# A change to a kernel

A Trainium2 kernel in raw Bass. Each change is traced through the code before it is run; then its result is given, and at the end why.

## The inputs

From the reference program:

~~~python
D_MODEL = 1024
BATCH = 1
SEQ = 1024
DEPTH = 1
CHUNK = 64
N_META = 16
EPS = 1e-6
POOL_GROUPS = 4
POOL_WINDOWS = (2, 4, 8, 16)
POOL_WIDTH = D_MODEL // 4
POOL_GDIM = POOL_WIDTH // POOL_GROUPS
CONV_WIDTH = D_MODEL // 4
CONV_KSIZE = 31
FOX_HEADS = 8
FOX_HEAD_DIM = 64
FOX_WIDTH = FOX_HEADS * FOX_HEAD_DIM
Q_BLOCK = 128
N_BRANCH = 3
IN_SPLITS = (POOL_WIDTH, CONV_WIDTH, CONV_WIDTH, FOX_WIDTH, FOX_WIDTH, FOX_WIDTH, FOX_HEADS, N_BRANCH * D_MODEL)
N_IN = sum(IN_SPLITS)
N_GROUPS = 4
EXPERTS_PER_GROUP = 4
N_EXPERTS = N_GROUPS * EXPERTS_PER_GROUP
TOP_K = 2
EXPERT_HIDDEN = D_MODEL // 4
MAX_STREAM_OFFSET = 4096
D_RNN = D_MODEL
LRU_BLOCK_W = 256
LRU_BLOCKS = D_RNN // LRU_BLOCK_W
CONV_W = 4
LRU_C = 8.0
MLA_HEADS = 16
V_HEAD = D_MODEL // MLA_HEADS
QK_NOPE = 64
QK_ROPE = 32
QK_HEAD = QK_NOPE + QK_ROPE
Q_LORA = 768
KV_LORA = 256
ROPE_THETA = 10000.0
N_BRANCH_2 = 2
IN_SPLITS_2 = (D_RNN, D_RNN, Q_LORA, KV_LORA, QK_ROPE, N_BRANCH_2 * D_MODEL)
def setup_inputs(seed=0):
    out = dict(first_inputs(seed))
    for name, value in second_inputs(seed + 1).items():
        if name != "x":
            out[name + "_2"] = value
    return out
def setup_inputs(seed=0):
    import zlib
    import numpy as np
    out = dict(_drawn_inputs(seed))
    spreads = {}
    factors = {'router_g_b': 3.791,
     'router_e_b': 6.258,
     'lru_ba_2': 54.642,
     'lru_bx_2': 33.655,
     'q_a_g_2': 4.033,
     'kv_a_g_2': 3.708,
     'q_norm_g_2': 4.871,
     'k_norm_g_2': 4.809,
     'router_group_b_2': 17.303,
     'router_expert_b_2': 13.926}
    for name, (base, spread) in spreads.items():
        noise = np.random.default_rng([zlib.crc32(name.encode()), seed]).standard_normal(out[name].shape)
        drawn = base * np.exp(spread * noise) if base else spread * noise
        out[name] = __import__('jax').numpy.asarray(drawn.astype(out[name].dtype))
    for name, factor in factors.items():
        out[name] = (out[name] * factor).astype(out[name].dtype)
    return out
~~~

## The kernel

This version passes the check below. Parts that the changes do not touch are left out, as marked.

~~~python
from contextlib import ExitStack, contextmanager
import concourse.bass as bass
from concourse import mybir
F32 = mybir.dt.float32
F32R = mybir.dt.float32r
BF16 = mybir.dt.bfloat16
I32 = mybir.dt.int32
U32 = mybir.dt.uint32
ALU = mybir.AluOpType
ACT = mybir.ActivationFunctionType
AX = mybir.AxisListType
P = 128
D = 1024
KD = D // P
S = 1024
NT = S // P
META = 16
BANK = 512
HALVES = [(0, BANK), (BANK, S)]
# ... lines 20 to 24 left out
H1, DH = 8, 64
T1 = S + META
AT_A, AT_BV, AT_Q, AT_K, AT_BG = 0, 2, 4, 8, 12
# ... lines 28 to 38 left out
ONE_ROW = 96
class Steps:
    def __init__(self, eng, sem):
        self.eng, self.sem, self.total, self.base, self.n = eng, sem, 0, 0, 0
# ... lines 43 to 46 left out
    def enter(self, i, per):
        self.base, self.n = i * per + self.total, 0
    def leave(self, passes, per):
        assert self.n == per, (self.n, per)
        self.total += passes * per
        self.base, self.n = self.total, 0
class Stage:
    def __init__(self, nc, name, ctx):
        self.nc, self.name, self.ctx, self.sems = nc, name, ctx, []
    def sb(self, name, shape, dt=F32):
        return self.ctx.enter_context(self.nc.sbuf_tensor(f"{self.name}_{name}", shape, dt))
    def ps(self, name, shape=(P, BANK), dt=F32):
        return self.ctx.enter_context(self.nc.psum_tensor(f"{self.name}_{name}", list(shape), dt))
    def banks(self, name, n):
        return [self.ps(f"{name}{i}") for i in range(n)]
    def sem(self, name):
        s = self.nc.alloc_semaphore(f"{self.name}_{name}")
        self.sems.append(s)
        return s
    def sem_n(self, name, n=2):
        return [self.sem(f"{name}{i}") for i in range(n)]
# ... lines 68 to 70 left out
        st = Stage(nc, name, ctx)
# ... lines 72 to 77 left out
        last = pe.matmul(out, lhsT, rhs, start=(n == 0), stop=(n == len(pairs) - 1))
# ... lines 79 to 87 left out
def split(eng, own, raw, high, low, step=False):
# ... lines 89 to 97 left out
def constants(nc, st0, rows):
    ident = st0.sb("ident", [P, P])
# ... lines 100 to 116 left out
    with stage(nc, "const") as st:
# ... lines 118 to 120 left out
        s_rows = st.sem("rows_loaded")
# ... lines 122 to 124 left out
        with nc.Block() as block:
            @block.vector
            def _(dve):
# ... lines 128 to 140 left out
                g, at, _ = where["qk_g"]
# ... lines 142 to 172 left out
    for name, (g, at, n) in where.items():
        out[name] = cols[g][:, at:at + n]
    g, at, _ = where["qk_g"]
    out["qk_g"] = cols[g][:, at:at + 2]
    g, at, n = where["latent_g"]
    assert where["kv_a_g"][:2] == (g, at + n) and where["k_g"][:2] == (where["qk_g"][0], where["qk_g"][1] + 1)
    out["latent_g"] = cols[g][:, at:at + (QL + KVL) // P]
    return dict(ident=ident, identb=identb, ones=ones, zeros=zeros,
                causal=(causal_qk, causal_kq), chunk=(chunk_qk, chunk_kq)), out
def norm_to_features(nc, cst, name, load, g_row, uT, first, prefetch):
    n = len(load)
    R = 4
    with stage(nc, name) as st:
# ... lines 186 to 188 left out
        ss = st.sb("sums", [P, n])
        ms = st.sb("mean", [P, n])
        root = st.sb("root", [P, n])
        inv = st.sb("inverse", [P, n])
        turn = [st.banks(f"turn{q}_", 2) for q in range(2)]
        s_g = st.sem("gain_loaded")
        s_pre = st.sem("prefetched")
        s_x = st.sem_n("x_loaded", R)
        s_sum = st.sem("sums_ready")
        s_mean = st.sem("mean_ready")
        s_root = st.sem("root_ready")
        s_inv = st.sem("inverse_ready")
# ... lines 201 to 204 left out
        with nc.Block() as block:
# ... lines 206 to 218 left out
            def halves(t):
                rows = load[t][1]
                at = first + sum(r for _, r in load[:t])
                for h in range(2):
                    src = turn[t % 2][h][:].rearrange("p (c t) -> p c t", c=4)[:, :, 0:rows]
# ... lines 224 to 246 left out
            def _(dve):
# ... lines 248 to 253 left out
                for t in range(n + 1):
                    if t < n:
                        rows = load[t][1]
                        at = slice(t, t + 1)
# ... lines 258 to 284 left out
def project_features(nc, name, w, c0, runs, uT, pieces, out, spill=(), along=None):
    src = chunked(w)
    npc = len(pieces)
    share = [(npc + 1) // 2, npc // 2]
    with stage(nc, name) as st:
        raw = [st.sb(f"raw{p}", [P, KD, P]) for p in range(2)]
# ... lines 291 to 304 left out
        with nc.Block() as block:
            @block.sync
            def _(sp):
                def load(i, f, o):
                    for p in range(2):
                        at = f * P + (c0 + P * p)
# ... lines 311 to 349 left out
            def copy_out(eng, e):
                for p in range(2):
                    eng.sem_inc(s_free[e][p], share[e])
                def copies(i, f, o):
                    for p in range(2):
                        for n in range(e, npc, 2):
                            a, b = pieces[n]
                            eng.wait_ge(s_acc[p], npc * i + n + 2)
                            dst = out[:, bass.ds(o + p, 1), a:b].rearrange("p a t -> p (a t)")
                            if e:
                                ins = eng.copy(dst, acc[p][n][:, 0:b - a])
                            else:
                                ins = eng.tensor_copy(dst, acc[p][n][:, 0:b - a])
                            ins.then_inc(s_free[e][p], 1)
                passes(eng, copies)
# ... lines 365 to 376 left out
def forget_sums(raw, bias, uT, neg_f):
    def along(st):
# ... lines 379 to 387 left out
        s_out = st.sem("sums_stored")
# ... lines 389 to 422 left out
def mixers_and_projections(nc, cst, col, pool_w, w_in, runs, uT, pT, v):
    src = chunked(w_in)
# ... lines 425 to 429 left out
    with stage(nc, "mixers") as st:
# ... lines 431 to 438 left out
        raw = [st.sb(f"raw{p}", [P, KD, P]) for p in range(2)]
# ... lines 440 to 451 left out
        s_v = st.sem("v_ready")
# ... lines 453 to 475 left out
        with nc.Block() as block:
            @block.sync
            def _(sp):
# ... lines 479 to 482 left out
                def load(i, f, o, _):
                    for p in range(2):
                        at = f * P + P * p
                        sp.wait_ge(s_w, 2 * i + p + 1)
                        sp.dma_start(raw[p][:], src[:, :, bass.ds(at, P)]).then_inc(s_raw[p], 16)
                passes(sp, load)
                for c in range(VC):
                    sp.wait_ge(s_w, QK + c + 1)
                    sp.dma_start(raw[c % 2][:], src[:, :, C_V1 + c * P:C_V1 + (c + 1) * P]).then_inc(s_raw[c % 2], 16)
            @block.gpsimd
            def _(pool):
                own = Steps(pool, st.sem("pool_step"))
                pool.sem_inc(s_w, 2)
                def split_weights(i, f, o, _):
                    own.enter(i, 4)
# ... lines 498 to 501 left out
                own.leave(passes(pool, split_weights), 4)
# ... lines 503 to 508 left out
            def _(act):
                for c in range(NCH):
                    act.activation(pT[:, AT_BG + c, :], pT[:, AT_BG + c, :], ACT.Sigmoid).then_inc(s_sig, 1)
                act.sem_inc(s_free, NPC)
                def copies(i, f, o, factor):
                    for p in range(2):
                        for n, (a, b) in enumerate(PIECES1):
                            act.wait_ge(s_acc, NPC * (2 * i + p) + n + 1 + 2 * NPC)
                            dst = pT[:, bass.ds(o + p, 1), a:b].rearrange("p c t -> p (c t)")
                            act.activation(dst, acc[n][:, 0:b - a], ACT.Copy, scale=factor).then_inc(s_free, 1)
                passes(act, copies)
                def norm_step(c):
                    if c == 1:
                        for k in range(NCH):
                            for h, (a, b) in enumerate(HALVES):
                                act.wait_ge(s_cent, 2 * k + h + 1)
                                act.activation(sq[:, k, a:b], y[:, k, a:b], ACT.Square).then_inc(s_sq, 1)
                    if c == 2:
                        for h, (a, b) in enumerate(HALVES):
# ... lines 528 to 535 left out
                for c in range(VC + 1):
                    if c < VC:
                        for n, (a, b) in enumerate(PIECES1):
# ... lines 539 to 541 left out
                            act.copy(vT[c % 2][:, a:b], acc[n][:, 0:b - a]).then_inc(s_free, 1)
                    if c:
                        for n, (t, m, rows) in enumerate(groups):
                            act.wait_ge(s_turn, len(groups) * (c - 1) + n + 1)
                            act.copy(v[0:rows, t:t + m, (c - 1) * P:c * P],
                                     turned[n][0:rows, 0:m * P].rearrange("p (t d) -> p t d", t=m)).then_inc(s_v, 1)
                    norm_step(c)
            @block.vector
            def _(dve):
# ... lines 551 to 554 left out
                for c in range(NCH):
# ... lines 556 to 561 left out
                    for half, s in enumerate((s2, s4)):
                        r = slice(GD * half, GD * half + GD)
                        last = dve.scalar_tensor_tensor(
                            out=diff[r, c, :], in0=s[r, META:T1], scalar=1.0 / WINDOWS[2 * c + half],
                            in1=x[r, META:T1], op0=ALU.mult, op1=ALU.subtract)
# ... lines 567 to 571 left out
                dve.sem_inc(s_glu, 1)
                for j in range(TAPS):
                    for c in range(NCH):
                        w = col["conv_w"][:, NCH * j + c:NCH * j + c + 1]
                        x = glu[:, c, j:j + S]
                        if j == 0:
                            ins = dve.tensor_scalar(y[:, c, :], x, w, col["conv_b"][:, c:c + 1], ALU.mult, ALU.add)
                        else:
                            dve.wait_ge(s_y, NCH * (j - 1) + c + 1)
                            ins = dve.scalar_tensor_tensor(out=y[:, c, :], in0=x, scalar=w, in1=y[:, c, :],
                                                           op0=ALU.mult, op1=ALU.add)
                        ins.then_inc(s_y, 1)
                for c in range(NCH):
                    for h, (a, b) in enumerate(HALVES):
# ... lines 586 to 589 left out
                for c in range(NCH):
                    for h, (a, b) in enumerate(HALVES):
                        dve.tensor_tensor(y[:, c, a:b], y[:, c, a:b], ps[0][h][:], ALU.subtract).then_inc(s_cent, 1)
                for h, (a, b) in enumerate(HALVES):
                    dve.wait_ge(s_var, h + 1)
                    dve.tensor_scalar(rt[:, a:b], ps[0][h][:], EPS, None, ALU.add).then_inc(s_eps, 1)
                for h, (a, b) in enumerate(HALVES):
                    dve.wait_ge(s_root, h + 1)
                    dve.reciprocal(rt[:, a:b], rt[:, a:b]).then_inc(s_eps, 1)
# ... lines 599 to 602 left out
            def _(pe):
                pe.sem_inc(s_acc, 2 * NPC)
# ... lines 605 to 614 left out
                for k in range(NCH):
                    pe.wait_ge(s_diff, 2 * k + 2)
                    for h, (a, b) in enumerate(HALVES):
                        pe.matmul(ps[k][h][:], pw[:, k, :], diff[:, k, a:b], start=True, stop=True).then_inc(s_pool, 1)
                def norm_step(c):
                    if c == 1:
# ... lines 621 to 623 left out
                        for h, (a, b) in enumerate(HALVES):
                            products(pe, ps[0][h][:], [(mean_w[:], y[:, k, a:b]) for k in range(NCH)]).then_inc(s_mean, 1)
                    if c == 2:
                        for h, (a, b) in enumerate(HALVES):
                            pe.wait_ge(s_sq, NCH + h + 1)
                            pe.wait_ge(s_cent, NCH + h + 1)
                            products(pe, ps[0][h][:], [(mean_w[:], sq[:, k, a:b]) for k in range(NCH)]).then_inc(s_var, 1)
                for c in range(VC + 1):
                    if c < VC:
                        pe.wait_ge(s_w, QK + c + 3)
                        for n, (a, b) in enumerate(PIECES1):
                            pe.wait_ge(s_free, NPC * (QK + c) + n + 1)
                            split_products(pe, acc[n][:, 0:b - a],
                                           [([w[:, k, :] for w in wb[c % 2]], [u[:, k, a:b] for u in uT])
                                            for k in range(KD)]).then_inc(s_acc, 1)
                    if c:
                        pe.wait_ge(s_free, NPC * (QK + c + 1))
                        if c == 1:
                            pe.wait_ge(s_ev, 2 * NCH)
                        for n, (t, m, rows) in enumerate(groups):
                            if c > 1:
                                pe.wait_ge(s_v, len(groups) * (c - 2) + n + 1)
                            for q in range(m):
                                last = pe.transpose(turned[n][0:rows, q * P:(q + 1) * P],
                                                    vT[(c - 1) % 2][:, (t + q) * P:(t + q) * P + rows], cst["ident"][:])
                            last.then_inc(s_turn, 1)
                    norm_step(c)
def attention(nc, cst, name, heads, off, dq, masks, load_head, loads, v, oT, bias_row, prefetch=None):
# ... lines 652 to 659 stand in the diff
    for i in range(NT):
        end = off + P * (i + 1)
        maxima += [(i, n, a, min(b, end)) for n, (a, b) in enumerate(zip(cuts, cuts[1:])) if a < end]
    units = []
    for n, (a, b) in enumerate(HALVES):
        for t in range(NK):
            d0 = P * t - off
            if d0 < b:
# ... lines 668 to 694 stand in the diff
        s_row = st.sem_n("max_row_loaded")
        s_v = st.sem_n("v_copied")
        s_mx = st.sem("max_scores_ready")
        s_mxfree = st.sem("max_bank_free")
        s_nm = st.sem("neg_max_ready")
        s_nmt = st.sem("neg_max_turned")
        s_rows = st.sem("neg_rows_ready")
# ... lines 702 to 786 stand in the diff
                        ins = pe.matmul(out[0:rows, c0 - a:c1 - a], cst["identb"][:, 0:rows],
# ... lines 788 to 905 stand in the diff
    starts = [sum(kk[:b]) for b in range(NB)]
    NU = 2 * NB
    CREDIT = 2 * NU
    with stage(nc, "merge1") as st:
        raw = [st.sb(f"raw{q}", [P, KD, P]) for q in range(2)]
        wg = [[st.sb(f"wg_{n}{b}", [P, KD, P], F32R) for n in ("high", "low")] for b in range(NB)]
        wy = [st.sb(f"wy{p}", [P, sum(kk), P]) for p in range(2)]
        sg = [st.sb(f"gate{b}", [P, BANK]) for b in range(NB)]
        pr = [st.sb(f"gated{b}", [P, BANK]) for b in range(NB)]
        ps_g, ps_y = st.banks("gates", NB), st.banks("branch", NB)
        s_raw = st.sem_n("gate_w_loaded")
        s_w = st.sem_n("branch_w_loaded")
        s_go = st.sem("may_load")
        s_split = st.sem("gate_w_split")
        s_gy = st.sem("unit_ready")
        s_sg = st.sem("gate_ready")
        s_done = st.sem("unit_used")
        with nc.Block() as block:
            @block.sync
            def _(sp):
                gsrc = w_in[:, C_G1:C_G1 + NB * D].rearrange("(c p) (b n) -> b p c n", p=P, b=NB)
                with sp.Fori(0, KD // 2) as i:
                    for p in range(2):
                        m = P * (2 * i + p)
                        for b in range(NB):
                            u = NB * p + b
                            sp.wait_ge(s_split, 2 * NB * i + u + 1)
                            sp.dma_start(raw[u % 2][:], gsrc[b, :, :, bass.ds(m, P)]).then_inc(s_raw[u % 2], 16)
                            if b == 0:
                                sp.wait_ge(s_gy, NU * (2 * i + p + 1))
                                sp.sem_inc(s_go, 1)
                                for n in range(NB):
                                    sp.dma_start(wy[p][:, starts[n]:starts[n] + kk[n], :],
                                                 chunked(outs[n])[:, :, bass.ds(m, P)]).then_inc(s_w[p], 16)
            @block.gpsimd
            def _(pool):
                own = Steps(pool, st.sem("pool_step"))
                pool.sem_inc(s_split, 2)
                with pool.Fori(0, KD // 2) as i:
                    own.enter(i, 2 * 2 * NB)
                    for p in range(2):
                        for b in range(NB):
                            u = NB * p + b
                            pool.wait_ge(s_raw[u % 2], 16 * NB * i + 16 * (u // 2) + 16)
                            pool.wait_ge(s_gy, NU * (2 * i + p + 1) + NB + b + 1)
                            split(pool, own, raw[u % 2][:], wg[b][0][:], wg[b][1][:], True).then_inc(s_split, 1)
                own.leave(KD // 2, 2 * 2 * NB)
            @block.tensor
            def _(pe):
                pe.sem_inc(s_gy, CREDIT)
                with pe.Fori(0, KD // 2) as i:
                    for p in range(2):
                        for h, (a, z) in enumerate(HALVES):
                            for b, (of, n) in enumerate(branch):
                                pe.wait_ge(s_done, NU * (2 * i + p) + NB * h + b + 1)
# ... lines 961 to 969 left out
            def _(act):
                with act.Fori(0, KD // 2) as i:
                    for p in range(2):
                        for u in range(NU):
                            act.wait_ge(s_gy, NU * (2 * i + p) + u + 1 + CREDIT)
                            act.activation(sg[u % NB][:], ps_g[u % NB][:], ACT.Sigmoid).then_inc(s_sg, 1)
            @block.vector
            def _(dve):
                own = Steps(dve, st.sem("dve_step"))
                dve.sem_inc(s_done, NB)
                per = 2 * 2 * (NB - 1)
                with dve.Fori(0, KD // 2) as i:
                    own.enter(i, per)
                    for p in range(2):
                        for h, (a, z) in enumerate(HALVES):
                            dst = mergedT[:, bass.ds(2 * i + p, 1), a:z].rearrange("p c t -> p (c t)")
                            for b in range(NB):
                                g = NU * (2 * i + p) + NB * h + b
                                dve.wait_ge(s_sg, g + 1)
                                dve.tensor_tensor(pr[b][:], ps_y[b][:], sg[b][:], ALU.mult).then_inc(s_done, 1)
                                dve.wait_ge(s_done, g + 1 + NB)
                                if b:
                                    own(dve.tensor_tensor(dst if b == NB - 1 else pr[0][:], pr[0][:], pr[b][:],
                                                          ALU.add))
                own.leave(KD // 2, per)
def output_and_router(nc, cst, name, mergedT, w_o, resid, g_row, routers, biases, h_out, v_out, logits):
    NL = NG + routers[1].shape[1]
    R_X = 4
    with stage(nc, name) as st:
        raw = [st.sb(f"raw{q}", [P, D]) for q in range(2)]
# ... lines 1000 to 1008 left out
        ss, ms, rt, inv = (st.sb(n, [P, NT]) for n in ("sums", "mean", "root", "inverse"))
# ... lines 1010 to 1012 left out
        s_raw = st.sem_n("w_loaded")
# ... lines 1014 to 1017 left out
        s_x = st.sem_n("resid_loaded", R_X)
# ... lines 1019 to 1023 left out
        s_inv = st.sem("inverse_ready")
        s_v = st.sem("v_ready")
# ... lines 1026 to 1029 left out
        s_sv = st.sem_n("v_stored")
        s_sh = st.sem_n("h_stored", R_X)
        with nc.Block() as block:
            @block.sync
            def _(sp):
# ... lines 1035 to 1040 left out
                with nc.allow_non_contiguous_dma(reason="router columns"):
                    sp.dma_start(wr[:, :, 0:NG], chunked(routers[0])).then_inc(s_r, 16)
                    sp.dma_start(wr[:, :, NG:], chunked(routers[1])).then_inc(s_r, 16)
                    sp.dma_start(br[:, 0:NG], biases[0].to_broadcast((P, NG))).then_inc(s_r, 16)
                    sp.dma_start(br[:, NG:], biases[1].to_broadcast((P, NL - NG))).then_inc(s_r, 16)
                    sp.dma_start(g[:], g_row.to_broadcast((P, D))).then_inc(s_r, 16)
                for t in range(NT):
                    sp.wait_ge(s_h, 2 * t + 2)
                    sp.dma_start(h_out[t * P:(t + 1) * P, :], x[:, t % R_X, :]).then_inc(s_sh[t % R_X], 16)
                    sp.wait_ge(s_v, t + 1)
# ... lines 1051 to 1060 left out
            def _(pe):
                def project_first():
                    pe.wait_ge(s_m, 2)
                    for k in range(KD):
                        pe.wait_ge(s_w, k + 1)
                        for t in range(2):
                            for h, (a, b) in enumerate(HALVES):
# ... lines 1068 to 1074 left out
                def project(t):
                    pe.wait_ge(s_m, t + 1)
                    for h, (a, b) in enumerate(HALVES):
# ... lines 1078 to 1169 left out
def route_tokens(nc, cst, name, experts, logits, r):
    E, EG, NB = experts, experts // NG, block_count(experts)
    BIG = 1e30
    with stage(nc, name) as st:
# ... lines 1174 to 1183 left out
        count, nb, ends = (st.sb(n, [P, E]) for n in ("count", "nb", "ends"))
# ... lines 1185 to 1192 left out
        s_exp = st.sem("exponent")
# ... lines 1194 to 1304 left out
def run_experts(nc, cst, name, experts, w1, w3, w2, v_d, y_d, r):
    NB = block_count(experts)
    KH = HID // P
    HK = KD // 2
    with stage(nc, name) as st:
        shape = [[P, 2, HK, HID], [P, 2, HK, HID], [P, KH, D]]
        raw, hi, lo = ([[st.sb(f"w{n}{j}_{p}", shape[j], dt) for j in range(3)] for p in range(2)]
# ... lines 1312 to 1322 left out
        s_hi = [st.sem(f"w{j}_high_ready") for j in range(3)]
        s_lo = [st.sem(f"w{j}_low_ready") for j in range(3)]
# ... lines 1325 to 1346 left out
        with nc.Block() as block:
# ... lines 1348 to 1512 left out
            def _(dve):
# ... lines 1514 to 1517 left out
                def rest_of_rows(i, p):
                    for h in range(2):
                        dve.wait_ge(s_xh, 2 * (2 * i + p) + h + 1)
                        at = [t[:, HK * h:HK * (h + 1), :].rearrange("p c t -> p (c t)") for t in xT[p]]
# ... lines 1522 to 1556 left out
def combine(nc, name, r, h_d, y_d, g_row, out_d):
    with stage(nc, name) as st:
# ... lines 1559 to 1562 left out
        ss, ms, rt, inv = (st.sb(n, [P, NT]) for n in ("sums", "mean", "root", "inverse"))
# ... lines 1564 to 1566 left out
        s_sum = st.sem("summed")
        s_ss, s_ms, s_rt, s_inv, s_out = (st.sem(n) for n in ("sum_ready", "mean_ready", "root_ready",
                                                             "inverse_ready", "out_ready"))
# ... lines 1570 to 1619 left out
def recurrent_branch(nc, cst, col, w_in, wa, wx, uT, mergedT, scratch):
# ... lines 1621 to 1623 left out
    CW = 4
# ... lines 1625 to 1631 left out
    src = chunked(w_in)
    with stage(nc, "rnn") as st:
        raw = [st.sb(f"raw{j}", [P, KD, P]) for j in range(2)]
# ... lines 1635 to 1657 left out
        with nc.Block() as block:
# ... lines 1659 to 1743 left out
            def _(dve):
                own = Steps(dve, st.sem("dve_step"))
                TT, TS, STT = dve.tensor_tensor, dve.tensor_scalar, dve.scalar_tensor_tensor
# ... lines 1747 to 1810 left out
def rotations_and_rotated_key(cst, raw, pos_i, g, tables, uT, kpe):
# ... lines 1812 to 1818 left out
    def along(st):
# ... lines 1820 to 1850 left out
        def vector(dve):
            own = Steps(dve, s_step)
            TT, TS, STT = dve.tensor_tensor, dve.tensor_scalar, dve.scalar_tensor_tensor
# ... lines 1854 to 1878 left out
def queries_keys_values(nc, cst, col, w_uq, w_ukv, lat, inv_l, kpe, tables, q_d, k_d, v):
    NQ, NKV = QL // P, KVL // P
    half = ROPE // 2
    QU, KU = H2 * QKH // BANK, H2 * (QKN + VH) // BANK
    NU = QU + KU
# ... lines 1884 to 1890 left out
        ss, ms, rt, iv = ([st.sb(f"{n}{i}", [P, H2]) for i in range(2)] for n in ("sums", "mean", "root", "inverse"))
# ... lines 1892 to 1907 left out
        s_out = st.sem("out_ready")
# ... lines 1909 to 2064 left out
def first_block(nc, cst, col, a, x2_d):
# ... lines 2066 to 2070 left out
    with stage(nc, "block1") as st:
        logits = st.sb("logits", [P, NT, NG + NE1])
        with ExitStack() as inner:
            def sb(name, shape, dt=F32):
                return inner.enter_context(nc.sbuf_tensor(name, shape, dt))
# ... lines 2076 to 2091 left out
            def load_head(sp, p, j, q_aug, k_aug, sem):
                rows = slice(DH * p, DH * p + DH)
                sp.dma_start(q_aug[0:DH, :], pT[rows, bass.ds(AT_Q + j, 1), META:T1].rearrange("p c t -> p (c t)")).then_inc(sem, 16)
                sp.dma_start(k_aug[0:DH, :], pT[rows, bass.ds(AT_K + j, 1), :].rearrange("p c t -> p (c t)")).then_inc(sem, 16)
                sp.dma_start(k_aug[DH:DH + 1, :], negf_d[bass.ds(2 * j + p, 1), :]).then_inc(sem, 16)
# ... lines 2097 to 2108 left out
def second_block(nc, cst, col, a, x_d, out):
# ... lines 2110 to 2115 left out
    with stage(nc, "block2") as st:
        logits = st.sb("logits", [P, NT, NG + NE2])
        mem = ExitStack()
        oT = lat = mem.enter_context(nc.sbuf_tensor("latents_then_oT2", [P, KD, S], F32))
        v_mem = ExitStack()
        v = v_mem.enter_context(nc.sbuf_tensor("v2_tokens", [P, NT, H2 * VH], F32))
        with ExitStack() as latent_mem:
            def sb(name, shape, dt=F32):
                return latent_mem.enter_context(nc.sbuf_tensor(name, shape, dt))
# ... lines 2125 to 2145 left out
            def load_head(sp, p, j, q_aug, k_aug, sem):
                for dst, src in ((q_aug, q_d), (k_aug, k_d)):
                    sp.dma_start(dst[0:QKH, :], src[bass.ds(2 * j + p, 1)].rearrange("a r s -> (a r) s")).then_inc(sem, 16)
# ... lines 2149 to 2167 left out
    rows = [(n, row_of(ap, ap.shape[0] // P), ap.shape[0] // P, P) for n, ap in vectors]
# ... lines 2169 to 2172 left out
        cst, col = constants(nc, st, rows)
# ... lines 2174 to 2187 left out
~~~

## The check

Each version is built for the chip and then run in the instruction-level simulator with its race detector on. The run must end, and the outputs must be finite and agree with the reference within bounds. A version can fail by a data race, a semaphore race, a deadlock, NaN or inf, wrong values, a read of memory that it has not written, or a refusal by the build. The simulator fills memory that was never written with NaN and refuses most reads of bytes that still belong to an earlier tile.

## Change 1, to the kernel above

~~~diff
--- before.py
+++ after.py
@@ -652,8 +652,8 @@
     mask_qk, mask_kq = masks
     T = S + off
     NK = -(-T // P)
-    k_max = dq + bias_row
-    k_all = ONE_ROW + 1
+    one_row = dq + bias_row
+    k_all = one_row + 1
     cuts = [0] + [c for c in (off + P * (BANK // P - (1 if off else 0)),
                               off + P * (2 * (BANK // P) - (1 if off else 0))) if c < T] + [T]
     maxima = []
@@ -668,27 +668,31 @@
                 units.append((n, t, max(a, d0), (max(a, d0), min(b, d0 + P)) if d0 + P > a else None))
     NM, NU = len(maxima), len(units)
     NPC = len(cuts) - 1
-    R_M, R_P = 2, 4
-    R_S = 3 if NU % 3 == 0 else 2
-    PER_UNIT, FIRST = 2, 1
-    TURN_AT = FIRST + -(-NM // PER_UNIT) + 1
-    assert NM % R_M == 0 and NU % R_S == 0 and 2 * NU % R_P == 0 and TURN_AT < NU
+    ends = [[u for u in range(NU) if units[u][0] == n][-1] for n in range(2)]
+    R_M, R_S, R_P, R_H = 2, 3, 2 if off else 3, 3
+    PER_UNIT, FIRST = 2, 2
+    TURN_AT = FIRST + -(-NM // PER_UNIT)
+    HIGH_AT = 7
+    INV1_AT, OUT1_AT, INV0_AT = 3, NM // 2 + 2, NM - 2
+    assert TURN_AT < NU - 1 and ends[0] + 2 < NU
+    inv_d = nc.dram_tensor(f"{name}_inverse", (2, 2, BANK), F32).ap()
     with stage(nc, name) as st:
-        raw = [st.sb("q", [k_all, S]), st.sb("k", [k_all, T])]
-        hi = [[st.sb(f"{n}_hi{p}", [k_all, w], F32R) for p in range(2)] for n, w in (("q", S), ("k", T))]
-        lo = [[st.sb(f"{n}_lo{p}", [k_all, w], F32R) for p in range(2)] for n, w in (("q", S), ("k", T))]
-        v_aug = [st.sb(f"v{p}", [P, NK, P]) for p in range(2)]
+        raw = [[st.sb(f"{n}{p}", [k_all, w]) for n, w in (("q", S), ("k", T))] for p in range(2)]
+        hi = [[st.sb(f"{n}_hi{p}", [k_all, w], F32R) for n, w in (("q", S), ("k", T))] for p in range(R_H)]
+        lo = [[st.sb(f"{n}_lo{p}", [k_all, w], F32R) for n, w in (("q", S), ("k", T))] for p in range(2)]
+        v_aug = [st.sb(f"v{p}", [P, NK, DH + 1]) for p in range(2)]
         probs = [st.sb(f"probs{r}", [P, BANK]) for r in range(R_P)]
         pm = st.sb("piece_max", [P, NT, NPC])
         nm = [st.sb(f"neg_max{p}", [P, NT]) for p in range(2)]
         nm_rows = [st.sb(f"neg_rows{p}", [NT, P], F32R) for p in range(2)]
-        inv = st.sb("inverse", [DH, BANK])
+        un = [st.sb(f"unscaled{n}", [DH + 1, BANK]) for n in range(2)]
+        sums = [st.sb(f"sums{n}", [P, BANK // P]) for n in range(2)]
         ps_m = st.banks("max", R_M)
         ps_s = st.banks("scores", R_S)
         ps_o = st.banks("out", 2)
         ps_t = st.ps("turned")
         s_init = st.sem("initialised")
-        s_load = st.sem("head_loaded")
+        s_load = st.sem_n("head_loaded")
         s_pre = st.sem("prefetched")
         s_hi = st.sem("high_ready")
         s_lo = st.sem("low_ready")
@@ -702,85 +706,116 @@
         s_sc = st.sem("scores_ready")
         s_exp = st.sem("probs_ready")
         s_pv = st.sem("probs_used")
-        s_outfree = st.sem_n("out_bank_free")
+        s_un = st.sem("out_copied")
+        s_sum = st.sem_n("sums_loaded")
+        s_inv = st.sem("sums_inverted")
+        s_keep = st.sem("inverse_stored")
+        s_wide = st.sem_n("inverse_spread")
+        s_out = st.sem("out_ready")
+        def out_slot(h, n):
+            r = DH * (h % 2)
+            return oT[r:r + DH, h // 2, HALVES[n][0]:HALVES[n][1]]
         with nc.Block() as block:
             @block.sync
             def _(sp):
+                def row_of_maxima(h):
+                    sp.wait_ge(s_rows, h + 1)
+                    sp.dma_start(hi[h % R_H][0][one_row:one_row + 1, :].bitcast(F32),
+                                 nm_rows[h % 2][:].bitcast(F32)).then_inc(s_row[h % 2], 16)
+                def inverse_of(h, n):
+                    k = 2 * h + n + 1
+                    keep = inv_d[h % 2, n]
+                    sp.wait_ge(s_un, k)
+                    sp.dma_start(sums[n][:], un[n][DH:DH + 1, :]).then_inc(s_sum[n], 16)
+                    sp.wait_ge(s_inv, k)
+                    sp.dma_start(keep.rearrange("(p f) -> p f", p=P), sums[n][:]).then_inc(s_keep, 16)
+                    sp.wait_ge(s_keep, 16 * k)
+                    sp.dma_start(out_slot(h, n), keep.rearrange("(a f) -> a f", a=1).to_broadcast((DH, BANK))
+                                 ).then_inc(s_wide[n], 16)
                 sp.wait_ge(s_init, 1)
-                def row_of_maxima(h, p):
-                    sp.wait_ge(s_rows, h + 2)
-                    sp.dma_start(hi[0][p][ONE_ROW:ONE_ROW + 1, :].bitcast(F32), nm_rows[p][:].bitcast(F32)).then_inc(s_row[p], 16)
-                load_head(sp, 0, 0, raw[0], raw[1], s_load)
-                sp.wait_ge(s_lo, 2)
-                load_head(sp, 1, 0, raw[0], raw[1], s_load)
-                row_of_maxima(0, 0)
-                def pair(j, last):
-                    row_of_maxima(2 * j + 1, 1)
-                    if prefetch:
+                load_head(sp, 0, 0, raw[0][0], raw[0][1], s_load[0])
+                sp.wait_ge(s_init, 2)
+                load_head(sp, 1, 0, raw[1][0], raw[1][1], s_load[1])
+                row_of_maxima(0)
+                for h in range(heads):
+                    if h + 2 < heads:
+                        p = h % 2
+                        sp.wait_ge(s_lo, 2 * h + 2)
+                        load_head(sp, p, h // 2 + 1, raw[p][0], raw[p][1], s_load[p])
+                    if h:
+                        inverse_of(h - 1, 1)
+                    inverse_of(h, 0)
+                    if h + 1 < heads:
+                        row_of_maxima(h + 1)
+                    if prefetch and h % 2:
                         for dst, src in prefetch:
-                            sp.dma_start(dst(j), src(j)).then_inc(s_pre, 16)
-                    if not last:
-                        sp.wait_ge(s_lo, 2 * (2 * j + 2))
-                        load_head(sp, 0, j + 1, raw[0], raw[1], s_load)
-                        row_of_maxima(2 * j + 2, 0)
-                        sp.wait_ge(s_lo, 2 * (2 * j + 3))
-                        load_head(sp, 1, j + 1, raw[0], raw[1], s_load)
-                with sp.Fori(0, heads // 2 - 1) as j:
-                    pair(j, False)
-                pair(heads // 2 - 1, True)
+                            sp.dma_start(dst(h // 2), src(h // 2)).then_inc(s_pre, 16)
+                inverse_of(heads - 1, 1)
                 if prefetch:
                     sp.wait_ge(s_pre, 16 * len(prefetch) * heads // 2)
             @block.gpsimd
             def _(pool):
                 own = Steps(pool, st.sem("pool_step"))
-                for r in raw:
-                    own(pool.memset(r[64:k_all, :], 0.0))
-                if bias_row:
-                    own(pool.memset(raw[0][DH:DH + 1, :], 1.0))
-                own(pool.memset(raw[1][ONE_ROW:ONE_ROW + 1, :], 1.0))
-                pool.sem_inc(s_init, 1)
-                for p in range(2):
-                    own(pool.memset(v_aug[p][:, :, DH:P], 1.0))
-                def copy_v(p, j):
+                def copy_v(h):
+                    if h >= 2:
+                        pool.wait_ge(s_pv, NU * (h - 1))
                     for t in range(NK):
                         rows = min(P, T - P * t)
-                        at = bass.ds((2 * j + p) * DH, DH)
-                        last = pool.tensor_copy(v_aug[p][0:rows, t, 0:DH], v[0:rows, t, at])
-                    last.then_inc(s_v[p], 1)
+                        last = pool.tensor_copy(v_aug[h % 2][0:rows, t, 0:DH], v[0:rows, t, h * DH:(h + 1) * DH])
+                    last.then_inc(s_v[h % 2], 1)
+                def split_low(h):
+                    if h >= 2:
+                        pool.wait_ge(s_sc, NU * (h - 1))
+                    for n, rows in enumerate((one_row, k_all)):
+                        pool.wait_ge(s_hi, 2 * h + n + 1)
+                        pool.tensor_tensor(lo[h % 2][n][0:rows, :], raw[h % 2][n][0:rows, :],
+                                           hi[h % R_H][n][0:rows, :].bitcast(F32), ALU.subtract).then_inc(s_lo, 1)
+                for q, k in raw:
+                    if bias_row:
+                        own(pool.memset(q[dq:dq + 1, :], 1.0))
+                    own(pool.memset(k[dq:k_all, :], 1.0))
+                    pool.sem_inc(s_init, 1)
                 for p in range(2):
-                    copy_v(p, 0)
-                with pool.Fori(0, heads // 2 - 1) as j:
-                    for p in range(2):
-                        pool.wait_ge(s_pv, NU * (2 * j + p + 1) + R_P)
-                        copy_v(p, j + 1)
+                    own(pool.memset(v_aug[p][:, :, DH:DH + 1], 1.0))
+                    own(pool.memset(lo[p][0][dq:k_all, :].bitcast(F32), 0.0))
+                split_low(0)
+                copy_v(0)
+                for h in range(1, heads):
+                    split_low(h)
+                    copy_v(h)
             @block.tensor
             def _(pe):
-                pe.sem_inc(s_pv, R_P)
-                def max_piece(h, p, m):
+                def max_piece(h, m):
                     i, n, a, b = maxima[m]
-                    pe.wait_ge(s_mxfree, NM * h + m + 1)
-                    out = ps_m[m % R_M]
+                    g = NM * h + m
+                    if g >= R_M:
+                        pe.wait_ge(s_mxfree, g - R_M + 1)
+                    out = ps_m[g % R_M]
                     d = off + P * i
-                    ins = pe.matmul(out[:, 0:b - a], hi[0][p][0:k_max, P * i:P * i + P],
-                                    hi[1][p][0:k_max, a:b], start=True, stop=True)
+                    q, k = hi[h % R_H]
+                    ins = pe.matmul(out[:, 0:b - a], q[0:one_row, P * i:P * i + P], k[0:one_row, a:b],
+                                    start=True, stop=True)
                     if a <= d < b:
                         ins = pe.matmul(out[:, d - a:d - a + P], cst["identb"][:], mask_qk[:],
                                         start=False, stop=True, skip_group_check=True)
                     ins.then_inc(s_mx, 1)
-                def turn_maxima(h, p):
+                def turn_maxima(h):
                     pe.wait_ge(s_nm, h + 1)
-                    pe.wait_ge(s_rows, h + 1)
-                    pe.transpose(ps_t[0:NT, 0:P], nm[p][:], cst["ident"][:]).then_inc(s_nmt, 1)
-                def scores(h, p, u):
+                    if h:
+                        pe.wait_ge(s_rows, h)
+                    pe.transpose(ps_t[0:NT, 0:P], nm[h % 2][:], cst["ident"][:]).then_inc(s_nmt, 1)
+                def scores(h, u):
                     n, t, first, masked = units[u]
                     a, b = HALVES[n]
+                    g = NU * h + u
                     rows = min(P, T - P * t)
-                    pe.wait_ge(s_exp, NU * h + u + 1)
-                    out = ps_s[u % R_S]
+                    if g >= R_S:
+                        pe.wait_ge(s_exp, g - R_S + 1)
+                    out = ps_s[g % R_S]
                     ks, qs = slice(P * t, P * t + rows), slice(first, b)
+                    (qh, kh), (ql, kl) = hi[h % R_H], lo[h % 2]
                     ins = products(pe, out[0:rows, first - a:b - a],
-                                   [(hi[1][p][:, ks], hi[0][p][:, qs]), (hi[1][p][:, ks], lo[0][p][:, qs]),
-                                    (lo[1][p][:, ks], hi[0][p][:, qs])])
+                                   [(kh[:, ks], qh[:, qs]), (kh[:, ks], ql[:, qs]), (kl[:, ks], qh[:, qs])])
                     if masked:
                         c0, c1 = masked
                         m0 = c0 - (P * t - off)
@@ -788,118 +823,109 @@
                                         mask_kq[:, m0:m0 + c1 - c0],
                                         start=False, stop=True, skip_group_check=True)
                     ins.then_inc(s_sc, 1)
-                def values(h, p, u):
+                def values(h, u):
                     n, t, first, _ = units[u]
                     a, b = HALVES[n]
+                    g = NU * h + u
                     rows = min(P, T - P * t)
-                    if t == 0:
-                        pe.wait_ge(s_outfree[n], h + 1)
-                    pe.wait_ge(s_exp, NU * h + u + 1 + R_S)
-                    pr = probs[(NU * p + u) % R_P]
-                    pe.matmul(ps_o[n][:, first - a:b - a], v_aug[p][0:rows, t, :], pr[0:rows, first - a:b - a],
+                    if t == 0 and h:
+                        pe.wait_ge(s_un, 2 * (h - 1) + n + 1)
+                    pe.wait_ge(s_exp, g + 1)
+                    pe.matmul(ps_o[n][0:DH + 1, first - a:b - a], v_aug[h % 2][0:rows, t, :],
+                              probs[g % R_P][0:rows, first - a:b - a],
                               start=(t == 0), stop=True, skip_group_check=True).then_inc(s_pv, 1)
-                def head(h, j, p, last):
-                    pe.wait_ge(s_row[p], 16 * j + 16)
-                    pe.wait_ge(s_v[p], j + 1)
+                pe.wait_ge(s_hi, 2)
+                for m in range(NM):
+                    max_piece(0, m)
+                turn_maxima(0)
+                for h in range(heads):
+                    pe.wait_ge(s_row[h % 2], 16 * (h // 2) + 16)
+                    pe.wait_ge(s_v[h % 2], h // 2 + 1)
                     pe.wait_ge(s_lo, 2 * h + 2)
                     for u in range(R_S - 1):
-                        scores(h, p, u)
+                        scores(h, u)
                     for u in range(NU):
                         if u + R_S - 1 < NU:
-                            scores(h, p, u + R_S - 1)
-                        if not last:
+                            scores(h, u + R_S - 1)
+                        if h + 1 < heads:
                             if u == FIRST:
                                 pe.wait_ge(s_hi, 2 * h + 4)
                             for m in range(PER_UNIT * (u - FIRST), PER_UNIT * (u - FIRST + 1)):
                                 if 0 <= m < NM:
-                                    max_piece(h + 1, 1 - p, m)
+                                    max_piece(h + 1, m)
                             if u == TURN_AT:
-                                turn_maxima(h + 1, 1 - p)
-                        values(h, p, u)
-                pe.wait_ge(s_hi, 2)
-                for m in range(NM):
-                    max_piece(0, 0, m)
-                turn_maxima(0, 0)
-                with pe.Fori(0, heads // 2 - 1) as j:
-                    head(2 * j, j, 0, False)
-                    head(2 * j + 1, j, 1, False)
-                last = heads // 2 - 1
-                head(2 * last, last, 0, False)
-                head(2 * last + 1, last, 1, True)
+                                turn_maxima(h + 1)
+                        values(h, u)
             @block.scalar
             def _(act):
-                act.sem_inc(s_exp, R_S)
-                def split_high(h, p, n):
-                    if n == 0:
-                        act.wait_ge(s_load, 16 * loads * (h + 1))
-                    rows = ONE_ROW if n == 0 else k_all
-                    act.copy(hi[n][p][0:rows, :], raw[n][0:rows, :]).then_inc(s_hi, 1)
-                def head(h, p, last):
+                def split_high(h):
+                    act.wait_ge(s_load[h % 2], 16 * loads * (h // 2 + 1))
+                    for n, rows in enumerate((one_row, k_all)):
+                        act.copy(hi[h % R_H][n][0:rows, :], raw[h % 2][n][0:rows, :]).then_inc(s_hi, 1)
+                def copy_out(h, n):
+                    act.wait_ge(s_pv, NU * h + ends[n] + 1)
+                    if h:
+                        act.wait_ge(s_out, 2 * (h - 1) + n + 1)
+                    act.copy(un[n][:], ps_o[n][0:DH + 1, :]).then_inc(s_un, 1)
+                split_high(0)
+                split_high(1)
+                for h in range(heads):
                     for u, (n, t, first, _) in enumerate(units):
                         a, b = HALVES[n]
+                        g = NU * h + u
                         rows = min(P, T - P * t)
-                        act.wait_ge(s_sc, NU * h + u + 1)
-                        act.wait_ge(s_pv, NU * h + u + 1)
-                        act.activation(probs[(NU * p + u) % R_P][0:rows, first - a:b - a],
-                                       ps_s[u % R_S][0:rows, first - a:b - a], ACT.Exp).then_inc(s_exp, 1)
-                        if u in (0, 1) and not last:
-                            split_high(h + 1, 1 - p, u)
-                split_high(0, 0, 0)
-                split_high(0, 0, 1)
-                with act.Fori(0, heads // 2 - 1) as j:
-                    head(2 * j, 0, False)
-                    head(2 * j + 1, 1, False)
-                head(heads - 2, 0, False)
-                head(heads - 1, 1, True)
+                        act.wait_ge(s_sc, g + 1)
+                        if g >= R_P:
+                            act.wait_ge(s_pv, g - R_P + 1)
+                        act.activation(probs[g % R_P][0:rows, first - a:b - a],
+                                       ps_s[g % R_S][0:rows, first - a:b - a], ACT.Exp).then_inc(s_exp, 1)
+                        if u == 1 and h:
+                            copy_out(h - 1, 1)
+                        if u == ends[0] + 2:
+                            copy_out(h, 0)
+                        if u == HIGH_AT and h + 2 < heads:
+                            split_high(h + 2)
+                copy_out(heads - 1, 1)
             @block.vector
             def _(dve):
                 own = Steps(dve, st.sem("dve_step"))
                 own(dve.memset(pm[:], 3.0 * MASKED))
-                for p in range(2):
-                    own(dve.memset(lo[0][p][ONE_ROW:k_all, :].bitcast(F32), 0.0))
-                own.leave(1, 3)
-                dve.sem_inc(s_rows, 1)
-                dve.sem_inc(s_mxfree, R_M)
-                for n in range(2):
-                    dve.sem_inc(s_outfree[n], 1)
-                def maxima_of(h, j, p, lag):
+                def invert(h, n):
+                    dve.wait_ge(s_sum[n], 16 * h + 16)
+                    dve.reciprocal(sums[n][:], sums[n][:]).then_inc(s_inv, 1)
+                def scale_out(h, n):
+                    dve.wait_ge(s_wide[n], 16 * h + 16)
+                    dst = out_slot(h, n)
+                    dve.tensor_tensor(dst, un[n][0:DH, :], dst, ALU.mult).then_inc(s_out, 1)
+                def maxima_of(h):
                     for m, (i, n, a, b) in enumerate(maxima):
-                        dve.wait_ge(s_mx, NM * h + m + 1)
-                        dve.tensor_reduce(pm[:, i, n:n + 1], ps_m[m % R_M][:, 0:b - a], AX.X,
+                        g = NM * h + m
+                        dve.wait_ge(s_mx, g + 1)
+                        dve.tensor_reduce(pm[:, i, n:n + 1], ps_m[g % R_M][:, 0:b - a], AX.X,
                                           ALU.max).then_inc(s_mxfree, 1)
-                    dve.wait_ge(s_mxfree, NM * h + NM + R_M)
-                    dve.tensor_reduce(nm[p][:], pm[:], AX.X, ALU.max, negate=True).then_inc(s_nm, 1)
-                    for n in range(2):
-                        rows = ONE_ROW if n == 0 else k_all
-                        dve.wait_ge(s_hi, 2 * h + n + 1)
-                        dve.tensor_tensor(lo[n][p][0:rows, :], raw[n][0:rows, :],
-                                          hi[n][p][0:rows, :].bitcast(F32), ALU.subtract).then_inc(s_lo, 1)
+                        if m == INV1_AT and h >= 2:
+                            invert(h - 2, 1)
+                        if m == OUT1_AT and h >= 2:
+                            scale_out(h - 2, 1)
+                        if m == INV0_AT and h:
+                            invert(h - 1, 0)
+                    dve.wait_ge(s_mxfree, NM * h + NM)
+                    dve.tensor_reduce(nm[h % 2][:], pm[:], AX.X, ALU.max, negate=True).then_inc(s_nm, 1)
                     dve.wait_ge(s_nmt, h + 1)
-                    if lag:
-                        dve.wait_ge(s_row[p], 16 * j)
-                    dve.tensor_copy(nm_rows[p][:], ps_t[0:NT, 0:P]).then_inc(s_rows, 1)
-                def out_of(h, j, p):
-                    for n, (a, b) in enumerate(HALVES):
-                        end = [u for u in range(NU) if units[u][0] == n][-1]
-                        dve.wait_ge(s_pv, NU * h + end + 1 + R_P)
-                        own(dve.reciprocal(inv[:], ps_o[n][DH:P, :]))
-                        dst = oT[DH * p:DH * p + DH, bass.ds(j, 1), a:b].rearrange("p a t -> p (a t)")
-                        dve.tensor_tensor(dst, ps_o[n][0:DH, :], inv[:], ALU.mult).then_inc(s_outfree[n], 1)
-                        dve.wait_ge(s_outfree[n], h + 2)
-                maxima_of(0, 0, 0, False)
-                def pair(j, first, last):
-                    maxima_of(2 * j + 1, j, 1, not first)
-                    out_of(2 * j, j, 0)
-                    if not last:
-                        maxima_of(2 * j + 2, j + 1, 0, True)
-                    out_of(2 * j + 1, j, 1)
-                pair(0, True, False)
-                own.leave(1, 4)
-                with dve.Fori(1, heads // 2 - 1) as j:
-                    own.enter(j - 1, 4)
-                    pair(j, False, False)
-                own.leave(heads // 2 - 2, 4)
-                pair(heads // 2 - 1, False, True)
+                    if h >= 2:
+                        dve.wait_ge(s_row[h % 2], 16 * (h // 2))
+                    dve.tensor_copy(nm_rows[h % 2][:], ps_t[0:NT, 0:P]).then_inc(s_rows, 1)
+                maxima_of(0)
+                for h in range(heads):
+                    if h + 1 < heads:
+                        maxima_of(h + 1)
+                    else:
+                        invert(h - 1, 1)
+                        scale_out(h - 1, 1)
+                        invert(h, 0)
+                    scale_out(h, 0)
+                invert(heads - 1, 1)
+                scale_out(heads - 1, 1)
 def merge_branches(nc, w_in, outs, uT, branch, mergedT):
     NB = len(outs)
     kk = [n for _, n in branch]
~~~

### Trace

1. The diff in order.
   - `one_row = dq + bias_row` replaces the fixed row 96, and `k_all = one_row + 1`.
   - New constants: `ends`, `R_H = 3`, `HIGH_AT`, `INV1_AT`, `OUT1_AT`, `INV0_AT`; `R_P = 2 if off else 3` and `TURN_AT` change. New DRAM tensor `inv_d`.
   - Buffers: `raw` doubles, `hi` goes from two to three, `v_aug` narrows to 65 columns. `un` and `sums` are new, `inv` goes. `s_load` becomes two semaphores; `s_un`, `s_sum`, `s_inv`, `s_keep`, `s_wide`, `s_out` replace `s_outfree`.
   - Sync: unrolled heads, with the sum's inverse routed through `sums`, DRAM and `oT`.
   - Pool: new memsets, `split_low`, `copy_v`.
   - Tensor: global indices `g`, credits removed, 65-row outputs.
   - Scalar: `split_high` two heads ahead, `copy_out` into `un`.
   - Vector: `invert`, `scale_out`, interleaved maxima.

2. Shapes. With off = 16, T = 1040 and NK = 9. The cuts are 0, 400, 912, 1040, so NM = 3 + 4*2 + 3 = 14. NU = 5 + 9 = 14, `ends` = [4, 13], TURN_AT = 9. With off = 0, the cuts are 0, 512, 1024, NM = 12, NU = 12, `ends` = [3, 11], TURN_AT = 8. The asserts hold (9 < 13, 8 < 11; 6 < 14, 5 < 12). Banks: 2 + 3 + 2 + 1 = 8.

3. Who writes each row? For dq = 64 with a bias row, q row 64 is 1.0, k row 64 is 1.0 until `load_head` puts negf there, and k row 65 stays 1.0. Row 65 of `hi` q comes from `row_of_maxima`. `lo` q rows 64 and 65 are zeroed and `split_low` rewrites row 64. For dq = 96, row 96 alone is treated so. Memset starts are 64 and 96. Sync waits `s_init` 1 before `raw[0]` and 2 before `raw[1]`. No unwritten row is read.

4. Can `hi[h % 3]` be overwritten while read? At head h, u = 7, scalar has waited `s_sc` NU*h + 8, so the scores of head h-1, the slot's old owner, are complete. PE waited `s_lo` 2h+2 before head h, so pool's reads are complete too. The row DMA for head h follows `s_rows` h+1, which follows a transpose issued after the scores of head h-3. The Trainium skill says matmuls complete in program order, so this closes.

5. `lo`, `raw`, `v_aug`. `split_low(2)` waits `s_sc` NU, meaning head 0 is done; `copy_v(2)` waits `s_pv` NU. Reload of `raw[0]` waits `s_lo` 2, which follows the scalar reads through `s_hi` and the pool reads. Load counts are 16*loads*(h//2+1) on a semaphore per parity, and the next load on that parity is gated by `s_lo`. All closed.

6. Rings of scores and probs. Score g waits exp g-2 in count (`g - R_S + 1`), so the slot's previous reader is done. Exp g waits `s_pv` g - R_P + 1. With R_P = 2, PE issues scores u+2 and then values u. Exp u+1 needs values u-1 only, so the pipeline moves.

7. Is there a cycle among sync, scalar and vector? Take off = 16, head 2. Scalar u = 1 does `copy_out(1, 1)`, waiting `s_out` 2. The vector order is (0,0)=1, (0,1)=2, (1,0)=3, and value 2 came inside `maxima_of(2)` during head 1. Sync then runs `inverse_of(1, 1)`, k = 4. Vector `invert(1, 1)` comes after m = 3 of `maxima_of(3)`, the fourth increment of `s_inv`. `scale_out(1, 1)` follows at m = 9. Scalar u = 6 does `copy_out(2, 0)`, waiting `s_out` 3, available after `maxima_of(2)`. Vector's `invert(2, 0)` at m = 12 comes from PE's u = 8 pieces, after scalar's u = 6 can run. Head 0 has no (h-2) calls, and the last head uses the else branch with `invert(h - 1, 1)`, `scale_out`, `invert(h, 0)` in matching order. No cycle.

8. Reuse of `un`, `sums` and `inv_d`. `copy_out(h, n)` waits the `s_out` of head h-1, which follows `s_wide[n]`, so `un[n]` and the DRAM slot's readers are finished. `s_keep` is waited at 16k before sync proceeds, so `sums[n]` has left before the next load. The one shared count has only one DMA in flight. Ordered.

9. PSUM accumulation. `ps_o[n][0:DH + 1, ...]` starts at t = 0 over all 512 columns (first = a in both halves), and later t values add. Row 64 is the ones column's sum. `copy_out` waits NU*h + ends[n] + 1; the next t = 0 waits `s_un`. No collision on that bank.

10. Operand legality of the new vector instruction. `dst = out_slot(h, n)` with `r = DH * (h % 2)` and `return oT[r:r + DH, h // 2, ...]`. Then `dve.tensor_tensor(dst, un[n][0:DH, :], dst, ALU.mult)`. For h = 0 both inputs start at partition 0. For h = 1, r = 64: in0 is `un[n][0:64]`, SBUF, start partition 0; in1 is `oT[64:128]`, SBUF, start partition 64. Is `un` perhaps in PSUM? No, `un = [st.sb(...)]`. Is `oT` in SBUF? Block 2 shows it as an `sbuf_tensor`, and the vector writes it in place. The removed code read `ps_o[n][0:DH, :]` from PSUM beside `inv[:]`, so only one input was in SBUF.

11. The rule. The Trainium skill's VectorE page says the compiler back end compares the start partitions of the SBUF inputs of `tensor_tensor` and refuses the instruction with NCC_IBIR297 when they differ. The output start is not part of that comparison, but here the output slice is also in1, so the spread inverse lies at 64 while the copied unscaled outputs lie at 0. Every odd head, in both blocks, emits two such instructions. The kept pooling code slices `s[r, ...]` and `x[r, ...]` by the same `r`, so it does not break the rule.

12. Remaining operands. `split_low` has both inputs at partition 0. `invert` has one input. The DMA from `un[n][DH:DH + 1, :]` (512 elements) into [128, 4] matches in count. SBUF growth is about 10 KiB per partition, and the total cannot be formed from the printed lines.

13. Weighing. The semaphore chains, rings and rows close. The one fault is step 10's instruction with SBUF inputs at partitions 0 and 64, present on every schedule and met while building, before any simulation. The forecast is a refusal by the build.

Verdict before the run: the build refuses it (chance of passing: 6 in 100).

### Result

The version passed the check.

## Why change 1 passed

A near version failed with a data race:

~~~text
RaceCondition: Single-core race (core 0)
WRITE(fox_q_lo0) without proper synchronization with prior op WRITE(fox_q_lo0) which is DVE instruction #173, but this WRITE is only synchronized with DVE instructions through #171.
Prior Instruction I-4297 : DVE Memset wait:S[fox_dve_step]>=1 out=[dt.float32@fox_q_lo0_set+65536:[[1024, 2], [1, 1024]]] mode=Const constant=0  update:S[fox_dve_step]++1
Current Instruction I-2666 :  PL TensorTensor wait:S[fox_high_ready]>=1 out=[dt.float32r@fox_q_lo0_set:[[1024, 65], [1, 1024]]] in=[dt.float32@fox_q0_set:[[1024, 65], [1, 1024]], dt.float32@fox_q_hi0_set:[[1024, 65], [1, 1024]]] op=AluOpType.subtract  update:S[fox_low_ready]++1
~~~

From that version to this one:

~~~diff
--- before.py
+++ after.py
@@ -778,4 +778,5 @@
                 for p in range(2):
                     own(pool.memset(v_aug[p][:, :, DH:DH + 1], 1.0))
+                    own(pool.memset(lo[p][0][dq:k_all, :].bitcast(F32), 0.0))
                 split_low(0)
                 copy_v(0)
@@ -890,6 +891,4 @@
                 own = Steps(dve, st.sem("dve_step"))
                 own(dve.memset(pm[:], 3.0 * MASKED))
-                for p in range(2):
-                    own(dve.memset(lo[p][0][dq:k_all, :].bitcast(F32), 0.0))
                 def invert(h, n):
                     dve.wait_ge(s_sum[n], 16 * h + 16)
~~~

The easiest place to break is row 64 of `lo[p][0]` in the stage with `dq` = 64 and the bias row. It is written twice: `pool.memset(lo[p][0][dq:k_all, :].bitcast(F32), 0.0)` covers rows 64 and 65, and `split_low` writes rows 0 to 64 through `lo[h % 2][n][0:rows, :]`.

In the near version the memset sat on the vector engine. The pool's subtract waits only on `s_hi`, which the scalar engine raises. The message names this pair: DVE Memset I-4297, two rows from +65536 (row 64), and Pool TensorTensor I-2666, 65 rows, ordered with DVE only through #171. The values would not show it: row 64 of q holds 1.0, whose low part should be zero too (inferred: the float32r copy of 1.0 is exact). The detector still refuses the unordered pair.

Here the memset is issued by the pool, inside `own(...)`, before `split_low(0)`. For `lo[0]`, the later `own` memsets for p = 1 also stand between. The body of `Steps` is left out; the message shows a stepped memset waiting on and raising its step semaphore.

The queue alone would not suffice on the chip: from start 64, partition 64 belongs to core 0, and from start 0 to core 4, and the Trainium skill's GPSIMD page says consecutive Pool instructions are no barrier between cores. Whether the last step's wait covers `lo[1]` lies in the lines left out. With `dq` = 96 the two writes do not overlap.

The trace in hindsight. The false conclusion is step 13's and the verdict's, drawn from the rule in step 11. Step 10 read the operands correctly: for odd heads, `dve.tensor_tensor(dst, un[n][0:DH, :], dst, ALU.mult)` has SBUF inputs at partitions 0 and 64. The Trainium skill's VectorE page says the compiler back end refuses this with NCC_IBIR297. The run disagrees: this build accepted it. The trace assumed that the check's build applies that test; no printed line shows it does.

The page's own hang model was not applied. By it, the instructions after such a `scale_out` write at partition 0 while the last output began at 64, so they are held; the hang condition is not met (not run on a chip).

Step 3 noted that rows 64 and 65 "are zeroed and `split_low` rewrites row 64" but never asked what orders the two writes. The pool block prints both, with the `own(...)` memset first. Step 12's 10 KiB fits the first block only; with `off` = 0 growth is about 12 KiB.

To carry over. When an initialising memset overlaps rows that a later instruction rewrites, check that the rewriter's engine is ordered after the memset's completion, and on Pool whether different cores serve the shared partition. A compiler refusal quoted from a skill page is weaker evidence when nothing shows that the check's build applies it.
